# A change to a kernel

A Trainium2 kernel in raw Bass. Each change is traced through the code before it is run; then its result is given, and at the end why.

## The inputs

From the reference program:

~~~python
D_MODEL = 1024
BATCH = 1
SEQ = 256
DEPTH = 2
DEC_BATCH = 1
DEC_SEQ = 256
PAST_LEN = 128
GRID_W = 64
D_FF = 2816
N_EVEN = (DEPTH + 1) // 2
N_ODD = DEPTH // 2
EPS = 1e-6
POOL_WIDTH = D_MODEL // 2
POOL_GROUPS = 4
POOL_GROUP_W = POOL_WIDTH // POOL_GROUPS
POOL_WINDOWS = (2, 4, 8, 16)
HYENA_WIDTH = D_MODEL // 2
HYENA_BANDS = 16
HYENA_EMB = 1 + 2 * HYENA_BANDS
HYENA_FILTER_HIDDEN = 64
HYENA_SHORT = 3
HYENA_MOD_SHIFT = 0.05
HYENA_DECAY_TARGET = 1e-2
HYENA_FAST_DECAY_PCT = 0.3
HYENA_SLOW_DECAY_PCT = 1.5
AB_IN = POOL_WIDTH + 3 * HYENA_WIDTH
AB_OUT = POOL_WIDTH + HYENA_WIDTH
N_HEADS = 16
HEAD_DIM = D_MODEL // N_HEADS
NA_MAX_ROWS = 8
NA_COLS = 16
kernel_name = "hybrid_pool_hyena_natten_encoder"
~~~

The reference program's inputs, by name, type and shape:

~~~text
x_prompt: float32 [1, 256, 1024]
x_sample: float32 [1, 256, 1024]
norm_g: float32 [2, 3, 1024]
ffn_w_gate: float32 [2, 2, 1024, 2816]
ffn_w_up: float32 [2, 2, 1024, 2816]
ffn_w_down: float32 [2, 2, 2816, 1024]
w_in_ab: float32 [1, 1024, 2048]
pool_w: float32 [1, 4, 128, 128]
pool_scale: float32 [1, 512]
short_w: float32 [1, 3, 1536]
short_b: float32 [1, 1536]
filt_w1: float32 [1, 33, 64]
filt_b1: float32 [1, 64]
filt_w2: float32 [1, 64, 64]
filt_b2: float32 [1, 64]
filt_w3: float32 [1, 64, 64]
filt_b3: float32 [1, 64]
filt_freq: float32 [1, 64]
filt_w_out: float32 [1, 64, 1024]
filt_deltas: float32 [1, 1024]
hyena_bias: float32 [1, 512]
w_out_ab: float32 [1, 1024, 1024]
w_qkv: float32 [1, 1024, 3072]
q_norm_g: float32 [1, 64]
k_norm_g: float32 [1, 64]
rpb: float32 [1, 16, 15, 31]
w_o: float32 [1, 1024, 1024]
~~~

## The kernel

This version passes the check below. Parts that the changes do not touch are left out, as marked.

~~~python
from contextlib import ExitStack
import numpy as np
import concourse.bass as bass
from concourse import mybir
F32 = mybir.dt.float32
F32R = mybir.dt.float32r
ACT = mybir.ActivationFunctionType
ALU = mybir.AluOpType
AX = mybir.AxisListType
P = 128
D = 1024
KD = D // P
# ... lines 13 to 53 left out
    def unit(self, i, j):
        return self.unit0 + self.per * i + j
# ... lines 56 to 112 left out
    def unit(self, step, n):
        return self.unit0 + step.block0 + n
# ... lines 115 to 119 left out
    unit, group, uses, set_uses, set_downs = 0, 0, [0] * 4, [0] * RAW_SETS, [0] * RAW_SETS
    for n, ph in enumerate(phases):
        ph.unit0, ph.group0, ph.uses0 = unit, group, list(uses)
# ... lines 123 to 133 left out
        ph.before = phases[n - 1] if n else None
        ph.next = phases[n + 1] if n + 1 < len(phases) else None
    return phases
def build_trunk(nc, a, y_prompt, y_sample):
# ... lines 138 to 145 left out
    with ExitStack() as ctx:
# ... lines 147 to 215 left out
        (wh2, wl2, qt, kt, vt, sqq, sqk, vs, qh, ql, kh, kl, braw, bmask, sc, pt, oh, ol, rsum, nmax, rq,
         rk) = region([
# ... lines 218 to 222 left out
            ("rq", [P, TT, 2]), ("rk", [P, TOK])])
# ... lines 224 to 252 left out
        s_mm, s_used, mx_done, exp_done, rs_done, p_done = (sem("s_mm"), sem("s_used"), sem("mx_done"), sem("exp_done"),
                                                            sem("rs_done"), sem("p_done"))
        t_mm, t_done, oh_done, ol_done = sem("t_mm"), sem("t_done"), sem("oh_done"), sem("ol_done")
        sqq_done, sqk_done, heads_done = sem("sqq_done"), sem("sqk_done"), sem("heads_done")
        q_mean, q_std, rq_done, k_mean, k_std, rk_done = (sem("q_mean"), sem("q_std"), sem("rq_done"), sem("k_mean"),
# ... lines 258 to 413 left out
        def phase_loop(eng, ph, body, after_first=None, first=0):
# ... lines 415 to 424 left out
        def _(act):
# ... lines 426 to 622 left out
            def attention(p, projects, attends, last):
# ... lines 624 to 669 left out
                if projects:
# ... lines 671 to 676 left out
                    act.activation(rq[:, :, :], bank[3][:, 0:2 * TT].rearrange("p (t h) -> p t h", t=TT), ACT.Sqrt,
                                   bias=cst[:, C_EPS:C_EPS + 1]).then_inc(q_std, 1)
# ... lines 679 to 740 left out
        def _(dve):
# ... lines 742 to 783 left out
            def norm_factor(norm):
                dve.wait_ge(std_done, norm + 1)
                dve.reciprocal(rbc[:, :], rbc[:, :]).then_inc(rbc_done, 1)
# ... lines 787 to 1065 left out
                                    gate(st)
                            if n == (3 if st.first else 2) and (ph.before or st.t):
                                if late:
                                    even_low(ph.steps[0])
                                    gate(st)
                                factor(st)
                                if filter_of(st) is not None:
                                    filter_layer(filter_of(st))
                            if n == 3 and (ph.before or st.t):
                                hidden(st)
                        else:
                            if n < 2 and prev.kind == "up" and prev.odd:
                                if n == 0:
                                    odd_low(prev, False)
                                    results(st, 0)
                                else:
                                    odd_low(prev, True)
                                    results(st, 1)
                            else:
                                results(st, n)
                            if n == 5 and st.ends and FFN_NEXT[st.ffn] is not None:
                                part_low(FFN_NEXT[st.ffn], st.d[0])
                            if n == 6 and st.ends and FFN_NEXT[st.ffn] is not None:
                                add_squares(FFN_NEXT[st.ffn], st.d[0], 0)
                        if ph.before is None and v in opening:
                            for d in opening[v]:
                                add_squares(0, d, d % 2)
                if ph.next:
                    last = ph.steps[-1]
                    part_low(FFN_NEXT[last.ffn], last.d[1])
                    split_low(dve, ph.next, 0, 1)
                    add_squares(FFN_NEXT[last.ffn], last.d[1], 1)
            opening = {1: (2, 3), 2: (4, 5), 3: (6, 7)}
            for d in range(KD):
                part_low(0, d)
                if d == 0:
                    block_low(dve, phases[0], 0)
                if d == 3:
                    block_low(dve, phases[0], 1)
            block_low(dve, phases[0], 2)
            block_low(dve, phases[0], 3)
            add_squares(0, 0, 0)
            add_squares(0, 1, 1)
            def attention(p, projects, attends, last):
                ph = by["qkv"]
                def maxima(h):
                    s, a_ = h // 2, h % 2
                    n = 4 * (p - 1) + h
                    dve.wait_ge(s_mm, n + 1)
                    for t in range(2):
                        dve.scalar_tensor_tensor(out=sc[:, h, t, :], in0=bank[4 + h % 2][:, t * SEQ:(t + 1) * SEQ],
                                                 scalar=rq[:, 2 * s + t, a_:a_ + 1],
                                                 in1=bmask[:, a_, (2 - 2 * t) * GRID_W:(6 - 2 * t) * GRID_W],
                                                 op0=ALU.mult, op1=ALU.add).then_inc(s_used, 1)
                    dve.wait_ge(s_used, 2 * (n + 1) + SCORE_CREDIT)
                    dve.tensor_reduce(nmax[:, h % 2, :], sc[:, h, :, :], AX.X, ALU.max, negate=True)\
                       .then_inc(mx_done, 1)
                def normalise(h):
                    n = 4 * (p - 1) + h
                    dve.wait_ge(exp_done, 2 * n + 2)
                    dve.reciprocal(rsum[:, h % 2, :], rsum[:, h % 2, :]).then_inc(rs_done, 1)
                    dve.wait_ge(rs_done, n + 1)
                    for t in range(2):
                        dve.tensor_scalar(sc[:, h, t, :], sc[:, h, t, :], rsum[:, h % 2, t:t + 1], None,
                                          ALU.mult).then_inc(p_done, 1)
                if projects:
                    if attends:
                        dve.wait_ge(ql_done, p)
                        scaled(ph, p, 0, qt[:, :], 0)
                    split_low(dve, *ahead(ph, p, 0, last))
                    if not attends:
                        dve.wait_ge(f_mm, 1)
                        for h in range(2):
                            for g in range(2):
                                dve.memset(heads[h * HD:(h + 1) * HD, g * HD:(g + 1) * HD], 1.0 / HD if g == h else 0.0)\
                                   .then_inc(heads_done, 1)
                        norm_factor(NORM_OF["qkv"])
                        scaled(ph, p, 0, qt[:, :], 0)
                        sums_cleared(NORM_OF["qkv"])
                if attends:
                    if not projects:
                        split_low(dve, by["w_o"], 0, 2)
                    dve.wait_ge(mask_done, p)
                    maxima(0)
                    maxima(1)
                    normalise(0)
                    normalise(1)
                if projects:
                    if attends:
                        dve.wait_ge(kl_done, p)
                    scaled(ph, p, 1, kt[:, :], 1)
                    split_low(dve, *ahead(ph, p, 1, last))
                if attends:
                    maxima(2)
                    maxima(3)
                    normalise(2)
                    normalise(3)
                if projects:
                    dve.wait_ge(k_std, p + 1)
                    dve.reciprocal(rk[:, 0:SEQ], rk[:, 0:SEQ]).then_inc(rk_done, 1)
# ... lines 1166 to 1177 stand in the diff
                    dve.tensor_tensor(ol[:, bass.ds(p - 1, 1), :], bank[7][:, :],
                                      oh[:, bass.ds(p - 1, 1), :].bitcast(F32), ALU.subtract).then_inc(ol_done, 1)
            def main_body(ph):
                def body(i, last):
                    for j in range(ph.per):
                        if last and ph.next:
                            evacuate(ph, i, j)
                        if not early(ph, i, j + 2):
                            split_low(dve, *ahead(ph, i, j, last))
                        if ph.name == "w_o" and isinstance(i, int) and i == 0 and j < 2:
                            if j == 1:
                                evacuate(ph, i, 0)
                                evacuate(ph, i, 1)
                        elif ph.name in NORM_OF and isinstance(i, int) and i == 0 and j < 2:
                            if j == 0:
                                norm_factor(NORM_OF[ph.name])
                            else:
                                evacuate(ph, i, 0)
                                evacuate(ph, i, 1)
                                sums_cleared(NORM_OF[ph.name])
                        elif not last or not ph.next:
                            evacuate(ph, i, j)
                return body
            for ph in phases:
                if ph.name == "w_in":
                    dve.wait_ge(pad_done, 1)
                if isinstance(ph, Run):
                    ffn_run(ph)
                    continue
                if ph.name == "qkv":
                    attention(0, True, False, False)
                    with dve.Fori(1, PAIRS - 1) as p:
                        attention(p, True, True, False)
                    attention(PAIRS - 1, True, True, True)
                    attention(PAIRS, False, True, False)
                    continue
                if ph.name == "w_in":
                    w_in_run(ph)
                else:
                    phase_loop(dve, ph, main_body(ph))
        @block.tensor
        def _(pe):
            def three(out, w, k, b, hi, lo, at, start, stop, between=None):
                pe.matmul(out, wh[w][:, k, :], hi[:, at, :], start=start, stop=False)
                if between:
                    pe.wait_ge(*between)
                pe.matmul(out, wh[w][:, k, :], lo[:, at, :], start=False, stop=False)
                return pe.matmul(out, wl[w][:, k, :], hi[:, at, :], start=False, stop=stop)
            def bank_read(ph, i, j):
                at_start = isinstance(i, int) and i == 0 and j < 2
                if ph.name == "w_o" and at_start and j == 0:
                    return evac, ph.group0 + EVAC_CREDIT
                if ph.name == "qkv":
                    look = 1 if j or at_start else 2 if isinstance(i, int) and i == 1 else 0
                    if j == 2 and isinstance(i, int) and i == 0:
                        look = 3
                else:
                    look = 1 if at_start else 2 if ph.name == "w_o" and j == 2 else 3
                return evac, ph.group(i, j) - look + EVAC_CREDIT
            def unit(ph, i, j, waits=None, hooks={}, ks=None, order=None):
                w = split_place(ph, i, j)[0]
                hi, lo = (ah, al) if ph.name == "w_out" else (oh, ol) if ph.name == "w_o" else (xh, xl)
                b = unit_bank(ph, i, j)
                order = order or range(ph.kt)
                ks = ks or order
                if ks[0] == order[0]:
                    pe.wait_ge(low, ph.unit(i, j) + 1 + LOW_CREDIT)
                if ks[0] == order[0] and (ph.name == "qkv" or isinstance(i, int) and i == 0 and j == 0):
                    pe.wait_ge(*bank_read(ph, i, j))
                after = None
                if ph.name != "qkv":
                    after = bank_read(ph, i + (j + 1) // ph.per, (j + 1) % ph.per)
                for k in ks:
                    if k in hooks:
                        hooks[k]()
                    if waits and waits[k]:
                        pe.wait_ge(*waits[k])
                    last = three(bank[b][:, :], w, k, b, hi, lo, k, start=k == order[0], stop=k == order[-1],
                                 between=after if k == order[-1] else None)
                if ks[-1] == order[-1]:
                    last.then_inc(unit_done, 1)
# ... lines 1259 to 1323 left out
            def w_in_run(ph):
# ... lines 1325 to 1379 left out
                unit(ph, 0, 1, hooks={1: lambda: norm_mean(norm)})
                unit(ph, 0, 2, hooks={4: filters})
                unit(ph, 0, 3)
                for i in range(1, KH):
                    if i == 1:
                        unit(ph, 1, 0)
                        unit(ph, 1, 1, hooks={7: filter_frequencies})
                        unit(ph, 1, 2, hooks={2: lambda: turn_u(0), 5: lambda: frequencies(0), 6: lambda: pool_mm(0)})
                    else:
                        unit(ph, i, 0, hooks={} if i == 2 else {4: lambda: inverse(i - 2)})
                        unit(ph, i, 1, hooks={**({3: lambda: inverse(0)} if i == 2 else {}), 5: lambda: pool_mm(i - 1)})
                        unit(ph, i, 2)
                    last = {7: lambda: inverse(KH - 2)} if i == KH - 1 else {}
                    unit(ph, i, 3, hooks={1: lambda: turn_u(i), 4 + (i < KH - 1): lambda: frequencies(i), **last})
# ... lines 1394 to 1396 left out
                unit(ph, 0, 0, waits=parts, ks=order[:5], order=order, hooks={order[1]: lambda: pool_mm(KH - 1)})
                unit(ph, 0, 1, ks=order[:5], order=order, hooks={order[4]: lambda: inverse(KH - 1)})
                for j in range(2):
                    unit(ph, 0, j, waits=parts, ks=order[5:], order=order)
            def attention(p, projects, attends, last_one):
# ... lines 1402 to 1404 left out
                    pe.wait_ge(s_used, 2 * n + SCORE_CREDIT)
                    for t in range(2):
                        at = s * SEQ + t * P
                        for a_ in range(2):
                            rows, out = slice(a_ * HD, (a_ + 1) * HD), bank[4 + a_][:, t * SEQ:(t + 1) * SEQ]
                            keys = slice(s * SEQ, (s + 1) * SEQ)
                            pe.matmul(out, qh[rows, at:at + P], kh[rows, keys], start=True, stop=False)
                            pe.matmul(out, qh[rows, at:at + P], kl[rows, keys], start=False, stop=False)
                            last = pe.matmul(out, ql[rows, at:at + P], kh[rows, keys], start=False, stop=True)
                    last.then_inc(s_mm, 2)
                def turn(h):
                    n = 4 * (p - 1) + h
                    pe.wait_ge(p_done, 2 * n + 2)
                    pe.wait_ge(t_done, n - 1 + TURN_CREDIT)
                    for k in range(2):
                        for t in range(2):
                            last = pe.transpose(bank[2 if h % 2 else 6][:, k * SEQ + t * P:k * SEQ + (t + 1) * P],
                                                sc[:, h, t, k * P:(k + 1) * P], ident)
                    last.then_inc(t_mm, 1)
                def values(pair, h):
                    s, a_ = h // 2, h % 2
                    n = 4 * pair + h
                    pe.wait_ge(t_done, n + 1 + TURN_CREDIT)
                    for k in range(2):
                        last = pe.matmul(bank[7][a_ * HD:(a_ + 1) * HD, s * SEQ:(s + 1) * SEQ],
                                         vs[:, 2 * s + k, a_ * HD:(a_ + 1) * HD], pt[:, h % 2, k, :],
                                         start=(k == 0), stop=(k == 1))
                    last.then_inc(pv_mm, 1)
                def key_mean():
                    pe.wait_ge(sqk_done, p + 1)
                    pe.wait_ge(heads_done, 4)
                    if attends:
                        pe.wait_ge(vs_done, p)
                    pe.matmul(bank[3][:, :], heads[:, :], sqk[:, :], start=True, stop=True).then_inc(k_mean, 1)
                def query_mean():
                    pe.wait_ge(sqq_done, p + 1)
                    pe.wait_ge(k_std, p + 1)
                    for t in range(TT):
                        last = pe.matmul(bank[3][:, 2 * t:2 * t + 2], sqq[:, t * P:(t + 1) * P],
                                         cst[:, C_HEAD:C_HEAD + 2], start=True, stop=True)
                    last.then_inc(q_mean, 1)
                def turn_values():
                    pe.wait_ge(evac, by["qkv"].group(p - 1, 2) + 1 + EVAC_CREDIT)
                    pe.wait_ge(q_std, p)
                    for t in range(TT):
                        last = pe.transpose(bank[3][:, t * P:(t + 1) * P], vt[:, t * P:(t + 1) * P], ident)
                    last.then_inc(v_mm, 1)
                def first_scores():
                    pe.wait_ge(kl_done, p)
                    pe.wait_ge(ql_done, p)
                    scores(0)
                def second_scores():
                    turn(0)
                    turn(1)
                    scores(1)
                def first_values():
                    pe.wait_ge(vs_done, p)
                    pe.wait_ge(ol_done, p - 1 + OUT_CREDIT)
                    values(p - 1, 0)
                    values(p - 1, 1)
                def second_values(pair):
                    values(pair, 2)
                    values(pair, 3)
                def leftovers():
                    turn_values()
                    if not isinstance(p, int) or p > 1:
                        second_values(p - 2)
                if not projects:
                    ph, ks = by["w_o"], range(KD - 1)
                    parts = [(ol_done, k + 1 + OUT_CREDIT) for k in range(KD)]
                    unit(ph, 0, 0, waits=parts, ks=ks, hooks={1: leftovers, 2: first_scores})
                    pe.wait_ge(evac, ph.group0 - 1 + EVAC_CREDIT)
                    unit(ph, 0, 1, ks=ks, hooks={1: lambda: scores(1), 4: lambda: (turn(0), turn(1))})
                    pe.wait_ge(vs_done, PAIRS)
                    unit(ph, 0, 2, ks=range(6), hooks={0: first_values, 2: lambda: (turn(2), turn(3)),
                                                               4: lambda: second_values(p - 1)})
                    for j in range(2):
                        unit(ph, 0, j, waits=parts, ks=[KD - 1])
                    unit(ph, 0, 2, waits=parts, ks=range(6, KD))
                    return
# ... lines 1485 to 1496 stand in the diff
                name = ph.name
                if name == "qkv":
                    attention(0, True, False, False)
                    attention(1, True, True, False)
                    with pe.Fori(2, PAIRS) as p:
                        attention(p, True, True, False)
                    continue
                if isinstance(ph, Run):
                    ffn_run(ph)
                    continue
                if name == "w_in":
                    w_in_run(ph)
                    continue
                if name == "w_o":
                    attention(PAIRS, False, True, False)
                for j in range(3 if name == "w_o" else 2, ph.per):
                    unit(ph, 0, j)
                with pe.Fori(1, ph.iters) as i:
                    for j in range(ph.per):
                        unit(ph, i, j)
        @block.gpsimd
        def _(pool):
            def onto(st, dst, src, landed):
                pool.dma_start(weights(st, dst)[:, 0, :], weights(st, src)[:, 0, :], accum_op=ALU.add).then_inc(landed, 16)
            of = lambda st, buf: weights(st, buf)[:, 0, :]
            def first_sums(st):
                for half in range(2):
                    pool.wait_ge(step_in[st.set][half], 16 * st.loads)
                if not st.by_transfer:
                    pool.tensor_tensor(of(st, B_S1), of(st, B_A21), of(st, B_A22), ALU.add).then_inc(sums, 1)
                    pool.wait_ge(sums, SUMS * st.number + 1)
                    pool.tensor_tensor(of(st, B_S2), of(st, B_S1), of(st, B_A11), ALU.add).then_inc(sums, 1)
                    pool.wait_ge(sums, SUMS * st.number + 2)
                    pool.tensor_tensor(of(st, B_S4), of(st, B_A12), of(st, B_S2), ALU.add).then_inc(sums, 1)
                    pool.tensor_tensor(of(st, B_S3), of(st, B_A11), of(st, B_A21), ALU.add).then_inc(sums, 1)
                    return
                pool.wait_ge(copy_in[st.set], 32 * st.copies)
                onto(st, B_S1, B_A22, sum_s1)
                onto(st, B_S3, B_A11, sum_s3)
            def second_sums(st):
                if not st.by_transfer:
                    return
                pool.wait_ge(sum_s1, 16 * (st.number + 1))
                onto(st, B_S2, B_S1, sum_s2)
                pool.wait_ge(sum_s2, 16 * (st.number + 1))
                onto(st, B_S4, B_S2, sum_s4)
            def ffn_run(ph):
                downs = [st for st in ph.steps if st.kind == "down"]
                for n, st in enumerate(downs):
                    if st.pair == 0:
                        first_sums(st)
                    second_sums(st)
                    if st.pair + 1 < KD // 2:
                        first_sums(downs[n + 1])
            ffn_run(by["run0"])
            ph = by["w_in"]
            pool.wait_ge(unit_done, ph.unit0 + UNIT_CREDIT)
            pool.memset(ppad[:, :, :, :], 0.0).then_inc(pad_done, 1)
            pool.wait_ge(mix_in, 16 * 7)
            step = 0
            for i in range(KH):
                g = KH - 1 - i
                if i:
                    pool.wait_ge(pooled, i)
                pool.wait_ge(evac, ph.group(i, 2) + 1 + EVAC_CREDIT)
                src, lo, hi = ppad[:, g, :, :], 0, PROW
                for n in range(g + 1):
                    back, ahead_ = (1, 0) if n == 0 else (2 ** (n - 1), 2 ** (n - 1))
                    lo, hi = lo + back, hi - ahead_
                    dst = win[n % 2]
                    pool.tensor_tensor(dst[:, :, lo:hi], src[:, :, lo - back:hi - back], src[:, :, lo + ahead_:hi + ahead_],
                                       ALU.add).then_inc(win_step, 1)
                    step += 1
                    pool.wait_ge(win_step, step)
                    src = dst
                mid = src[:, :, PAD:PAD + SEQ]
                inside = ppad[:, g, :, PAD:PAD + SEQ]
                pool.tensor_tensor(mid, mid, icnt[:, g:g + 1, :].to_broadcast([P, NSEQ, SEQ]), ALU.mult)\
                    .then_inc(win_step, 1)
                step += 1
# ... lines 1577 to 1643 left out
    given.update(constants(), v_params=parameter_rows(given))
# ... lines 1645 to 1658 left out
~~~

## The check

Each version is built for the chip and then run in the instruction-level simulator with its race detector on. The run must end, and the outputs must be finite and agree with the reference within bounds. A version can fail by a data race, a semaphore race, a deadlock, NaN or inf, wrong values, a read of memory that it has not written, or a refusal by the build. The simulator fills memory that was never written with NaN and refuses most reads of bytes that still belong to an earlier tile.

## Change 1, to the kernel above

~~~diff
--- before.py
+++ after.py
@@ -1166,12 +1166,12 @@
                     if attends:
                         dve.wait_ge(v_mm, p)
                     scaled(ph, p, 2, vt[:, :], unit_bank(ph, p, 2))
-                    dve.wait_ge(q_std, p + 1)
-                    dve.reciprocal(rq[:, :, :], rq[:, :, :]).then_inc(rq_done, 1)
                     dve.reciprocal(rk[:, SEQ:TOK], rk[:, SEQ:TOK]).then_inc(rk_done, 1)
                     dve.wait_ge(rk_done, 2 * (p + 1))
                     dve.scalar_tensor_tensor(out=kt[:, :], in0=kt[:, :], scalar=gqk[:, 0:1], in1=rk[:, :],
                                              op0=ALU.mult, op1=ALU.mult).then_inc(kn_done, 1)
+                    dve.wait_ge(q_std, p + 1)
+                    dve.reciprocal(rq[:, :, :], rq[:, :, :]).then_inc(rq_done, 1)
                     split_low(dve, *ahead(ph, p, 2, last))
                 if attends:
                     dve.wait_ge(oh_done, p)
@@ -1485,12 +1485,14 @@
                 if not attends:
                     unit(ph, 0, 0, waits=[(xl_done, chunk_base(4) + k + 1) for k in range(KD)])
                     unit(ph, 0, 1, hooks={1: lambda: norm_mean(4)})
-                    unit(ph, 0, 2, hooks={5: key_mean, 7: query_mean})
+                    unit(ph, 0, 2, hooks={5: key_mean})
+                    query_mean()
                     return
                 unit(ph, p, 0, hooks={2: leftovers})
                 first_scores()
                 unit(ph, p, 1)
-                unit(ph, p, 2, hooks={1: second_scores, 4: first_values, 5: key_mean, 7: query_mean})
+                unit(ph, p, 2, hooks={1: second_scores, 5: lambda: (first_values(), key_mean())})
+                query_mean()
                 turn(2)
                 turn(3)
             for ph in phases:
~~~

### Trace

1. Hunk 1 (DVE, projecting pairs): the `q_std` wait and the `rq` reciprocal move from before the second `rk` reciprocal to after the `kn_done` multiply. It touches `rq`, `rk`, `kt`, `q_std`, `rq_done`, `rk_done`, `kn_done`. Hunk 2 (PE): `query_mean` moves from hook k=7 of unit 2 to after the unit; `first_values` moves from k=4 to k=5, just before `key_mean`. It touches banks 3 and 7, `q_mean`, `k_mean`, `pv_mm`, `unit_done`.

2. Does unit 2 now deadlock? At p=1 it opens after its `low` and `evac` waits, runs `second_scores` at k=1, then `first_values` and `key_mean` at k=5. Both hooks keep their order and waits. For "qkv" `after = None`, so the k=6 and k=7 matmuls wait for nothing, and `unit_done` comes without `query_mean`. DVE's `scaled(ph, p, 2, ...)` needs that unit. `query_mean` then needs `sqq_done` and `k_std` at p+1, neither behind a DVE instruction after the new `q_std` wait on the printed lines. The p=0 call and the last projecting pair have the same shape. ACT's body is mostly left out, but q_mean is delayed only by two steps of matmuls that wait for nothing. No cycle appears.

3. Is bank 3 reused too early? `key_mean` waits `vs_done` p when attending; `query_mean` waits `k_std` p+1; the next `turn_values` waits `q_std`, which reaches p only after ACT has read the query means. Those lines close the bank's chain in its new position.

4. Did `rk[:, SEQ:TOK]` need the removed `q_std` wait? The key matmul fills all 512 columns of bank 3, and `query_mean` overwrites the low columns after `k_std`. DVE has already passed `dve.wait_ge(k_std, p + 1)` before the first half. The activation that writes `rk` is left out, but one `k_std` per pair is what permits overwriting bank 3, so it plausibly covers both halves.

5. Who reads `rq` next? In `attention(p+1)`, `maxima(0)` has `scalar=rq[:, 2 * s + t, a_:a_ + 1]`: a [P,1] operand produced by DVE and read by DVE. The Trainium skill's VectorE page says that DRAIN does not make such a same-engine read safe: a semaphore is needed, though one intervening op removed the staleness measured. Order on the queue alone is therefore not a recorded dependency.

6. What ordered it before? The old order was `rq` reciprocal, second `rk` reciprocal with `rk_done`, then `dve.wait_ge(rk_done, 2 * (p + 1))`. VectorE is strict FIFO, so completion of the later reciprocal carried the earlier one. Now the `rq` write stands after that wait, and no printed DVE line waits `rq_done`.

7. Does another wait close it? Take pair 0's write, read in p=1. Following it on DVE are `split_low(ahead(0,2))`, which signals `low` for unit (1,1), then `ql_done` 1, `scaled(1,0)` on unit (1,0), `split_low(ahead(1,0))` for unit (1,2), `mask_done` 1 and `s_mm` 1. PE reaches `scores(0)` after unit (1,0), inside `first_scores`; it has not waited for unit (1,1)'s `low`. Unit (1,0) needs `evac` up to pair 0's third group, issued before the moved reciprocal. `kl_done` and `ql_done` descend from `kn_done` and from `qt`, also earlier. So `s_mm` carries nothing after the `rq` write.

8. A middle trip, p=3, is the same: the `oh_done` wait concerns bank 7, and `ol_done` is tested by PE in `first_values`, after `scores(0)`. The first self wait of `maxima`, on `s_used`, follows both reads of `rq`. At the last trip, `attention(PAIRS)`, `scores(0)` runs inside w_o unit 0 whose `low` comes earlier than the write, so it does not close that trip. ACT's and `split_low`'s lines are left out; a wait on `rq_done` ahead of `mask_done` would close every trip.

9. The remaining write-after-read: ACT's next Sqrt into `rq` against `maxima(3)`; its guard is unprinted and its place relative to maxima is unchanged.

10. Weighed: the PE moves only remove dependencies ahead of `unit_done`. The suspicion left standing is `rq`, written and read on DVE with no printed wait between, where the code otherwise waits on itself (`rs_done`, `s_used`, `rk_done`). The likelier failure is a race report, unless an unprinted wait orders the pair.

Verdict before the run: it fails with a data race (chance of passing: 42 in 100).

### Result

The version failed with a data race.

~~~text
RaceCondition: Single-core race (core 0)
READ(rq) without proper synchronization with prior op WRITE(rq) which is DVE instruction #1430, but this READ is only synchronized with DVE instructions through #1429.
Prior Instruction I-6876 : DVE Reciprocal wait:S[q_std]>=1 out=[dt.float32@rq_set:[[8, 128], [1, 8]]] in=[dt.float32@rq_set:[[8, 128], [1, 8]]]  update:S[rq_done]++1
Current Instruction I-6901 : DVE TensorScalarPtr wait:S[s_mm]>=R[DVE_tmp_6898] out=[dt.float32@sc_set:[[2048, 128], [1, 256]]] in=[dt.float32@bank45_set:[[1024, 128], [1, 256]], dt.float32@rq_set:[[8, 128], [1, 1]], dt.float32@bmask_set+128:[[768, 128], [1, 256]]] op0=AluOpType.mult reverse0=False op1=AluOpType.add reverse1=False apply_transpose=False is_tensor_scalar_addr=False is_scalar_tensor_tensor=True is_tensor_tensor_scan=False negate_second_output=False  update:S[s_used]++1
~~~

## Trying a fix

Step 7 found this fault. DVE #1430 is pair 0's moved `rq` reciprocal, I-6876; the reading `scalar_tensor_tensor`, I-6901, is ordered only through #1429. A wait for `rq_done` at `p` beside `mask_done` supplies the order for every attending pair, before `maxima(0)`.

~~~diff
--- before.py
+++ after.py
@@ -1147,4 +1147,5 @@
                         split_low(dve, by["w_o"], 0, 2)
                     dve.wait_ge(mask_done, p)
+                    dve.wait_ge(rq_done, p)
                     maxima(0)
                     maxima(1)
~~~

Pairs 0 to p-1 have each added one to `rq_done`, so the count p is exact, the last call included. The producer is earlier on DVE and already past its `q_std` wait, so no cycle forms; the next increment follows this wait. Both moves and the early `kn_done` stay. The remaining risk is an unprinted ACT line that relied on the old order of `rq_done`, `kn_done` or `unit_done`; the wait likely also covers the next Sqrt through `mx_done`. Chance of passing: 86 in 100.

The patched version passed the check.

The run confirms that ordering the `rq` read after its write clears the race; the patched version was not run on a chip. The patch cures the fault and keeps every move of the change. It gives up only the freedom of DVE to start `maxima(0)` before the `rq` reciprocal completes. That the wait also covers ACT's next Sqrt through `mx_done` was a guess at left-out lines, and the run does not test it alone.

## Why change 1 failed

The message and the Trainium skill's VectorE page give the rule: DVE queue order alone does not protect a read after a write. Before the change, `dve.wait_ge(rk_done, 2 * (p + 1))` followed both reciprocals, so it covered the earlier `rq` write too.

On a chip the exposure is real in kind, but that page says one intervening DVE op removed the measured staleness, and DVE work such as `scaled(ph, p, 0, qt[:, :], 0)` lies between. Harm is therefore unclear (not run).

The trace in hindsight. The verdict was right, for the real cause. Steps 5 to 7 decided it and hold. Step 2 miscounts one thing: hooks run before the matmuls of their k, so `query_mean` is delayed by one step of three matmuls, the one at k=7, and not by two; nothing in the verdict rests on it. Steps 2, 4, 7, 8 and 9 leaned on left-out ACT or `split_low` lines; the failing run settles the doubt that step 10 leaves, since no hidden wait orders this pair. The patched version keeps the PE moves of steps 2 and 3, and the check reports no fault in them.

To carry over. When a DVE write moves past a semaphore wait on a later DVE instruction, check whether that wait was also what ordered the write before a later DVE read, and look for another wait before that read that covers the write: one on the write's own semaphore, or on an increment that can come only after the write has completed.
